# A change to a kernel

A Trainium2 kernel in Tile. Each change is traced through the code before it is run; then its result is given, and at the end why.

## The inputs

From the reference program:

~~~python
D_MODEL = 1024
BATCH = 1
SEQ = 2048
DEPTH = 1
CTX_LEN = 256
GRID_W = 64
ATT_HEADS = 8
ATT_KV_HEADS = 2
ATT_GROUP = ATT_HEADS // ATT_KV_HEADS
ATT_HEAD_DIM = 64
ATT_WIDTH = ATT_HEADS * ATT_HEAD_DIM
ATT_KV_WIDTH = ATT_KV_HEADS * ATT_HEAD_DIM
AXIS_DIM = ATT_HEAD_DIM // 2
ROPE_THETA = 10000.0
Q_BLOCK = 128
HG_HEADS = 4
HG_HEAD_DIM = 128
HG_WIDTH = HG_HEADS * HG_HEAD_DIM
MIX_WIDTH = ATT_WIDTH + HG_WIDTH
CHUNK = 64
D_FF = ((8 * D_MODEL // 3 + 255) // 256) * 256
EPS = 1e-6
IN_SIZES = (ATT_WIDTH, ATT_KV_WIDTH, ATT_KV_WIDTH, HG_WIDTH, HG_WIDTH, HG_WIDTH, HG_WIDTH, HG_WIDTH)
IN_COLS = sum(IN_SIZES)
IN_SPLIT_IDX = tuple(int(v) for v in np.cumsum(IN_SIZES)[:-1])
kernel_name = "hymba_gqa_hgrn2_prefix_dit_block"
_drawn_inputs = setup_inputs
def setup_inputs(seed: int = 0) -> dict:
    key = jax.random.key(seed)
    ks = jax.random.split(key, 17)
    nrm = lambda k, shape, s: jax.random.normal(k, shape, jnp.float32) * s
    return {
        "x": nrm(ks[0], (BATCH, SEQ, D_MODEL), 1.0),
        "c": nrm(ks[1], (BATCH, D_MODEL), 1.0),
        "ctx": nrm(ks[2], (BATCH, CTX_LEN, D_MODEL), 1.0),
        "c_ctx": nrm(ks[3], (D_MODEL,), 1.0),
        "w_mod": nrm(ks[4], (DEPTH, D_MODEL, 6 * D_MODEL), 0.5 * D_MODEL ** -0.5),
        "b_mod": nrm(ks[5], (DEPTH, 6 * D_MODEL), 0.02),
        "g_norm1": 1.0 + nrm(ks[6], (DEPTH, D_MODEL), 0.02),
        "w_in": nrm(ks[7], (DEPTH, D_MODEL, IN_COLS), D_MODEL ** -0.5),
        "g_q": 1.0 + nrm(ks[8], (DEPTH, ATT_HEAD_DIM), 0.02),
        "g_k": 1.0 + nrm(ks[9], (DEPTH, ATT_HEAD_DIM), 0.02),
        "lb_raw": nrm(ks[10], (DEPTH + 1, 2, HG_WIDTH), 0.5),
        "g_hg": 1.0 + nrm(ks[11], (DEPTH, HG_HEAD_DIM), 0.02),
        "w_out": nrm(ks[12], (DEPTH, MIX_WIDTH, D_MODEL), MIX_WIDTH ** -0.5),
        "g_norm2": 1.0 + nrm(ks[13], (DEPTH, D_MODEL), 0.02),
        "w_gu": nrm(ks[14], (DEPTH, D_MODEL, 2 * D_FF), D_MODEL ** -0.5),
        "w_down": nrm(ks[15], (DEPTH, D_FF, D_MODEL), D_FF ** -0.5),
        "g_final": 1.0 + nrm(ks[16], (D_MODEL,), 0.02),
    }
def setup_inputs(seed=0):
    import zlib
    import numpy as np
    out = dict(_drawn_inputs(seed))
    spreads = {}
    factors = {'ctx': 8.0,
     'c_ctx': 7.014,
     'g_norm1': 8.0,
     'g_q': 8.0,
     'g_k': 8.0,
     'lb_raw': 8.0,
     'g_hg': 8.0,
     'g_norm2': 8.0,
     'g_final': 2.861}
    for name, (base, spread) in spreads.items():
        noise = np.random.default_rng([zlib.crc32(name.encode()), seed]).standard_normal(out[name].shape)
        drawn = base * np.exp(spread * noise) if base else spread * noise
        out[name] = __import__('jax').numpy.asarray(drawn.astype(out[name].dtype))
    for name, factor in factors.items():
        out[name] = (out[name] * factor).astype(out[name].dtype)
    return out
~~~

## The kernel

This version passes the check below. Parts that the changes do not touch are left out, as marked.

~~~python
from contextlib import ExitStack
import numpy as np
import concourse.bass as bass
import concourse.tile as tile
from concourse import mybir
from concourse._compat import with_exitstack
F32 = mybir.dt.float32
F32R = mybir.dt.float32r
I32 = mybir.dt.int32
AF = mybir.ActivationFunctionType
ALU = mybir.AluOpType
AX = mybir.AxisListType
P = 128
D = 1024
KT = D // P
# ... lines 16 to 22 left out
NCH = T // P
# ... lines 24 to 27 left out
SP = 1
# ... lines 29 to 53 left out
def block_kernel(ctx: ExitStack, tc: tile.TileContext, a: dict, out: bass.AP, dbg=None):
# ... lines 55 to 57 left out
    def pool(stack, name, bufs=1, space=None, side=None):
        kw = dict(name=name, bufs=bufs, reuse_waits="tile", side=side)
        if space is not None:
            kw["space"] = space
        return stack.enter_context(tc.tile_pool(**kw))
# ... lines 63 to 80 left out
    NHF = NFF // 2
# ... lines 82 to 108 left out
        rw = sp.tile([P, 512], F32, tag=tag, name=f"rw_{name}", **({"bufs": QE} if tag == "qe" else {}))[:32, :P]
# ... lines 110 to 173 left out
    with ExitStack() as st:
# ... lines 175 to 189 left out
        def load_w(pieces):
            i = nchunk[0]
            nchunk[0] += 1
            ws = wst_p.tile([P, KT, 256], F32, tag="wst", name=f"ws{i}")
# ... lines 194 to 211 left out
        with ExitStack() as p1:
            ps_x = pool(p1, "ps_x", 4, PSUM)
            xh = pool(p1, "xh", 2)
            for gr in list(range(1, NTOK // 256)) + [0]:
                if gr == 0:
# ... lines 217 to 219 left out
                    xp2 = pool(p1, "xp3", 2, side="right")
# ... lines 221 to 224 left out
                for j in range(2):
# ... lines 226 to 234 left out
                    nc.vector.tensor_scalar(xt, xt, rs, None, op0=ALU.mult)
                    xs.append(xt)
                if gr == WL[0]:
                    first.append(load_w([(C_K, 256)]))
                if gr == WL[1]:
                    first.append(load_w([(C_HQ, 256)]))
                mo = 2 if gr == 0 else 0
                for kk in range(KT // 2):
                    pt = ps_x.tile([P, 512], F32, tag="t", name=f"xT{gr}_{kk}")
                    for i in range(2):
                        for j, xt in enumerate(xs):
# ... lines 246 to 249 left out
                    for i in range(2):
# ... lines 251 to 255 left out
                        else:
                            nc.vector.tensor_scalar(hh[:, cs], pt[:, cs], modc[:, mo, k:k + 1],
                                                    modc[:, mo + 1, k:k + 1], op0=ALU.mult, op1=ALU.add)
# ... lines 259 to 261 left out
                    (nc.vector if kk == 3 else nc.gpsimd).tensor_tensor(
                        hT[b][1][:, 2 * kk:2 * kk + 2, o:o + 256], hv, f32v(hi), op=ALU.subtract)
        evF = pool(st, "evF", 1, side="right")
        qp = pool(st, "qp", 1, side="right")
        ps_t = pool(st, "ps_t", 2, PSUM)
        ps_q = pool(st, "ps_q", 2, PSUM)
# ... lines 268 to 272 left out
        nc.vector.tensor_scalar(gqk[:, 0, :], gqk[:, 0, :], -ASCALE, None, op0=ALU.mult)
        def mod_chunk(j):
# ... lines 275 to 278 left out
            nc.vector.tensor_scalar(acc, wm[:, 0, :], sc[:, 0, 0:1], None, op0=ALU.mult)
            for k in range(1, KT):
                nc.vector.scalar_tensor_tensor(acc, wm[:, k, :], sc[:, k, 0:1], acc,
                                               op0=ALU.mult, op1=ALU.add)
# ... lines 283 to 289 left out
            nc.vector.tensor_tensor(row, row, pm[:1, :256], op=ALU.add)
            nc.sync.dma_start(modrow[:1, j * 256:(j + 1) * 256], row)
            yield
        def mm_cols(pm, w, b, c0):
            n = sizes[b]
            for k in range(KT):
                for i, (wi, hi) in enumerate(((0, 0), (0, 1), (1, 0))):
# ... lines 297 to 305 left out
        def both(e, pm):
            nc.scalar.activation(e, pm[:, 256:], AF.Copy)
            nc.vector.tensor_tensor(e, e, pm[:, :256], op=ALU.add)
# ... lines 309 to 319 left out
        def jobs_f(h, w):
            t0 = 0
            for b, n in enumerate(sizes):
                ft = evF.tile([P, 512, 2], F32, tag="ft", name=f"ft{h}{b}")
                for d in range(2):
# ... lines 325 to 328 left out
                    nc.vector.tensor_scalar(ft[:, :n, d], ft[:, :n, d], lbc[:, 1, dh:dh + 1],
                                            lbc[:, 0, dh:dh + 1], op0=ALU.mult, op1=ALU.add)
# ... lines 331 to 334 left out
        def tiles_of(ctx_too):
            t = 0
            for b, n in enumerate(sizes):
# ... lines 338 to 349 left out
        def jobs_g(c, w):
            for b, j, t in tiles_of(False):
# ... lines 352 to 357 left out
                nc.vector.tensor_tensor(e3, e3, ghg[:, None, :].to_broadcast([P, 2, P]), op=ALU.mult)
# ... lines 359 to 378 left out
        def qk_side(t, c):
# ... lines 380 to 385 left out
            raw = e[:, n:2 * n]
            src = s_qraw[c, lt * P:(lt + 1) * P, :] if isq else s_kraw[t * P:(t + 1) * P, :]
            nc.sync.dma_start(raw, src)
# ... lines 389 to 393 left out
            nc.scalar.activation(e[:, :n], raw, AF.Square)
            ss = sm.tile([P, 4], F32, tag="ss4", name=f"ss{name}")
            nc.vector.tensor_reduce(ss[:, :nh], hv(e[:, :n]), axis=AX.X, op=ALU.add)
# ... lines 397 to 399 left out
            nc.vector.tensor_tensor(x, hv(raw), rs[:, :, None].to_broadcast([P, nh, 64]), op=ALU.mult)
            nc.vector.tensor_tensor(x, x, gqk[:, 0 if isq else 1, None, :].to_broadcast([P, nh, 64]),
                                    op=ALU.mult)
            if lt is not None:
                y = hv(raw)
                y5 = raw.rearrange("p (h g s d) -> p h g s d", g=2, s=2, d=16)
                x5 = e[:, :n].rearrange("p (h g s d) -> p h g s d", g=2, s=2, d=16)
                sn = cs[:, 1, :].rearrange("p (g s d) -> p g s d", g=2, s=2)
                for g in range(2):
                    for s in range(2):
                        nc.vector.tensor_tensor(
                            y5[:, :, g, s, :], x5[:, :, g, 1 - s, :],
                            sn[:, g, s, :][:, None, :].to_broadcast([P, nh, 16]), op=ALU.mult)
                yield
                nc.gpsimd.tensor_tensor(x, x, cs[:, 0, None, :].to_broadcast([P, nh, 64]), op=ALU.mult)
                nc.vector.tensor_tensor(x, x, y, op=ALU.add)
            yield
            if isq:
                sk = qp.tile([P, 512], F32R, tag="sk", name=f"s{name}", bufs=SK)
                nc.scalar.activation(sk[:, n:], e[:, :n], AF.Copy)
                nc.vector.tensor_tensor(sk[:, :n], e[:, :n], f32v(sk[:, n:]), op=ALU.subtract)
# ... lines 421 to 432 left out
            else:
# ... lines 434 to 436 left out
                nc.vector.tensor_tensor(sk[:, :, 1, :], x, f32v(sk[:, :, 0, :]), op=ALU.subtract)
# ... lines 438 to 447 left out
        def first_maxima():
            early = w_pools[(len(steps) - 2) % 2].tile([P, 2, KT * 256], F32R, tag="wh", name="early")
            k0, kq = early[:, 0, :], early[:, 1, :]
            k1, qa = kq[:, :256], kq[:, 256:768]
            nc.sync.dma_start(f32v(k0), s_k[0][:, :2048])
# ... lines 453 to 458 left out
            for h in range(4):
                for k in range(4):
                    s = bank(h * 4 + k)
                    nc.tensor.matmul(s, qa[:, h * P:(h + 1) * P], k0[:, k * 512:(k + 1) * 512], start=True, stop=True)
# ... lines 463 to 481 left out
        side = []
# ... lines 483 to 485 left out
        def pump(n):
            if mqueue and next(mqueue[0], 0) == 0:
                mqueue.pop(0)
            since[0] += 1
            if side and len(active) < n and since[0] >= SP:
                active.append(side.pop(0))
                since[0] = 0
            for gen in list(active):
                if next(gen, 0) == 0:
# ... lines 495 to 504 left out
        for b in range(4):
            for gen, n in ((kv, 4 if b < 3 else 6), (hq, 2)):
                if b == 3 and gen is hq:
                    next(kv, 0)
                    w = load_w(steps[2][2])
                for _ in range(n):
                    next(gen)
        next(hq, 0)
        side += [qk_side(t, None) for t in range(NTOK // P)]
        order = ExitStack()
        order.enter_context(tc.manual_schedule(engines={mybir.EngineType.PE}))
        for i in range(2, len(steps)):
            f, c, _ = steps[i]
            wn = None
            if i in (3, 4):
                side += [qk_side(t + 2, c0) for t in range(NCH) for c0 in (i - 3,)]
# ... lines 521 to 523 left out
            if i == len(steps) - 2:
# ... lines 525 to 527 left out
                nc.vector.scalar_tensor_tensor(modc[:, 4, :], modc[:, 4, :], 1.0, gcol[:, 1, :],
                                               op0=ALU.add, op1=ALU.mult)
            if i == len(steps) - 1:
                early = first_maxima()
            for n, _ in enumerate(f(c, w)):
                if i == len(steps) - 1 and n > 2:
                    next(early, 0)
# ... lines 535 to 541 left out
        while side or active or mqueue:
            pump(PUMP)
        order.close()
    with ExitStack() as st:
        kvp = pool(st, "kvp", 1, side="right")
        qpl = pool(st, "qpl", 1, side="right")
        sm = pool(st, "sma", 3, side="right")
        pp = pool(st, "pp", 8, side="right")
        op = pool(st, "op", 1, side="right")
        ps_st = pool(st, "ps_st", 3, PSUM, side="right")
        ps_av = pool(st, "ps_av", 1, PSUM, side="right")
        hst = ctx.enter_context(ExitStack())
        hps = ctx.enter_context(ExitStack())
# ... lines 555 to 575 left out
        def later(d, f, *args):
            if d <= 0:
                f(*args)
            else:
                todo.setdefault(now[0] + d, []).append((f, args))
        class Unit:
# ... lines 582 to 604 left out
            def prepare(self):
# ... lines 606 to 613 left out
                if u:
# ... lines 615 to 617 left out
                    nc.gpsimd.tensor_tensor(self.kk, M, C, op=ALU.add)
                    for d in range(2):
                        getattr(nc, QI).tensor_tensor(self.Q[:, 1 - d, :], self.q, F[:, :, d], op=ALU.mult)
# ... lines 621 to 638 left out
            def level(self, pa=None):
# ... lines 640 to 659 left out
                def decayed():
                    nc.gpsimd.tensor_tensor(strided(M2[:], 0, odim), strided(M[:], 0, odim),
                                            strided(Tt[:], 2, [[8, g4], [3, 2], [0, hs]]), op=ALU.mult)
                def queries():
                    x = strided(self.Q[:], 0, [[2 * hs, nb // 2], [512 + hs, 2], [1, hs]])
                    nc.gpsimd.tensor_tensor(x, x, strided(Tt[:], 3, [[4, nb // 2], [-3, 2], [0, hs]]), op=ALU.mult)
                def crossed():
                    nc.gpsimd.tensor_tensor(strided(C[:], hs, idim), strided(M[:], hs, idim),
                                            strided(Tt[:], 1, [[8, g4], [5, 2], [0, hs]]), op=ALU.mult)
# ... lines 669 to 675 left out
            def extend(self, lv):
                while len(self.Ts) <= lv:
# ... lines 678 to 681 left out
                    nc.vector.tensor_reduce(T, self.Ts[l][:, :nb, :].rearrange("p (j s) d -> p j d s", s=2),
                                            axis=AX.X, op=ALU.mult)
                    self.Ts.append(T)
# ... lines 685 to 699 left out
            def forward(self, V, S):
                assert self.kt[0] is not None and S.setdefault('n', 0) == self.u
                S['n'] += 1
                order, S = S, S['t']
# ... lines 704 to 707 left out
                for c in range(self.nch):
                    later(STT[c], self.carry, c, ps, S, order)
            def carry(self, c, ps, S, order):
                if True:
                    g = self.t0 // P + c
                    assert order.setdefault('g', 0) == g
                    order['g'] += 1
                    if g == 0:
                        nc.vector.tensor_copy(S[:, 1, :], ps[:, :P])
                    else:
                        nc.vector.scalar_tensor_tensor(S[:, g + 1, :], S[:, g, :], self.T[:, c, 0:1],
                                                       ps[:, c * P:(c + 1) * P], op0=ALU.mult, op1=ALU.add)
# ... lines 720 to 725 left out
        class Readout:
# ... lines 727 to 734 left out
            def state(self, g, x, coef, add):
                t = self.states[g] = smh.tile([P, P], F32, tag="Sb", name=f"Sb{self.h}_{g}", bufs=8)
                nc.vector.scalar_tensor_tensor(t, x, coef, add, op0=ALU.mult, op1=ALU.add)
# ... lines 738 to 746 left out
            def output(self, u):
# ... lines 748 to 750 left out
                for c in range(3, -1, -1):
# ... lines 752 to 755 left out
                    nc.tensor.matmul(po[:, cs], Q[:, 0, cs], self.states.pop(g), start=False, stop=True)
# ... lines 757 to 769 left out
                later(GATE, nc.gpsimd.tensor_tensor, o3, o3, self.gt, ALU.mult)
                later(8, self.store, self.u, o, po, ss, self.gt)
            def scales(self, ss):
                ms = smh.tile([P, 4], F32, tag="ms", name=f"ms_o{self.h}{self.u}")
                nc.gpsimd.tensor_scalar(ms, ss, 1.0 / P, EPS / QSCALE ** 2, op0=ALU.mult, op1=ALU.add)
                rs = self.rs[id(ss)] = smh.tile([P, 4], F32, tag="rs", name=f"rs_o{self.h}{self.u}")
                nc.gpsimd.tensor_tensor(rs, ms, mhalf[:, :4], op=ALU.pow)
            def store(self, u, o, po, ss, gt):
                h, rs = self.h, self.rs.pop(id(ss))
# ... lines 779 to 782 left out
        class Recurrence:
            def __init__(self):
                self.lanes, self.made, self.ctx = {}, {}, {}
# ... lines 786 to 788 left out
                for h in range(NH):
# ... lines 790 to 797 left out
                    for i in range(4):
                        n = 4 * h + i
                        for d in range(2):
                            self.at(b + KEYS[i][d], self.close, n, d)
# ... lines 802 to 811 left out
                    for u, (c, o) in enumerate(zip(*((CHAIN, OUT) if h < NH - 1 else (CHAIN_LAST, OUT_LAST)))):
                        self.at(b + c, self.chain, h, u + 1)
                        self.at(b + o, self.output, h, u + 1)
            def at(self, x, f, *args):
                self.plan.setdefault(x, []).append((f, args))
            def prepare(self, n):
                self.made[n].prepare()
            def first_decay(self, n):
                self.made[n].extend(1)
            def diagonal(self, n):
                self.made[n].diagonal()
# ... lines 823 to 834 left out
            def close(self, n, d):
                self.made[n].keys(d)
# ... lines 837 to 841 left out
            def forward(self, n):
                self.made[n].forward(self.V[n // 4], self.S[n // 4])
            def readout(self, h):
                self.heads[h] = Readout(h, self.V[h], self.S[h],
                                        {u: self.made[4 * h + u - 1] for u in range(1, 5)}, self.ctx[h])
# ... lines 847 to 851 left out
            def begin(self, r):
                n = self.starts.get(r)
                if n is not None:
                    self.lanes[n % 2] = self.made[n]
                    if n % 4 == 0:
                        self.values(n // 4)
                n = self.starts.get(r + 1)
                if n is not None:
                    self.made[n] = Unit(n // 4, n % 4 + 1)
                    self.made[n].load()
            def decays(self, x):
                r = 2 * (x // NKT)
                for i in range(2):
                    for n, u in list(self.made.items()):
# ... lines 866 to 868 left out
            def step(self, x):
                for f, args in self.plan.pop(x, ()):
                    f(*args)
            def round(self):
# ... lines 873 to 879 left out
                parts = []
                for i, u in live:
                    parts.append(list(u.level(pa[:, i * 256:(i + 1) * 256])))
                    if u.lv == 7:
                        del self.lanes[i]
                for i in range(max(map(len, parts))):
                    for p in parts:
# ... lines 887 to 889 left out
        BATCHES = [[0, 8], [8, 18]]
        ROUNDS = [0, 1]
        EVENTS = [10, 20]
        class Item:
# ... lines 894 to 933 left out
            def scores(self, k):
# ... lines 935 to 945 left out
                if k % 2 and SUMS[p] in "PD":
                    later(ADD[SUMS[p]], self.add, p)
            def add(self, p):
# ... lines 949 to 953 left out
                (nc.gpsimd if SUMS[p] in "PQ" else nc.vector).tensor_tensor(t, a, self.pairs[p], op=ALU.add)
            def products(self, b):
                k0, k1 = BATCHES[b]
                if b == 0:
                    self.av = ps_av.tile([P, 512], F32, tag="av", name=f"av{self.nm}")
                for k in range(k0, k1):
# ... lines 960 to 965 left out
                for p in [p for p in range(k0 // 2, k1 // 2) if SUMS[p] == "."]:
# ... lines 967 to 978 left out
            def finish(self, ps, tag):
# ... lines 980 to 983 left out
                nc.vector.tensor_tensor(oo, self.ot[:, :256], pb[:, :256], op=ALU.mult)
# ... lines 985 to 1032 left out
        def load_wo(k, hf):
            hi, lo = wo[k][0][hf], wo[k][1][hf] = (wide or free).pop(0), free.pop(0)
            nc.sync.dma_start(f32v(lo), s_wo[k, :, hf * 512:(hf + 1) * 512])
        def split_wo(k, hf, eng, lag=0):
            hi, lo = wo[k][0][hf], wo[k][1][hf]
            nc.scalar.activation(hi, f32v(lo), AF.Copy)
            later(lag, eng.tensor_tensor, lo, f32v(lo), f32v(hi), ALU.subtract)
# ... lines 1040 to 1048 left out
        def split_mix(t, src, k0, k1, eng):
            mh, ml = mixed[t][1]
            pv = src.rearrange("p (k t) -> p k t", t=P)
            hv = mh[:, k0:k1, :]
            nc.scalar.activation(hv, pv, AF.Copy)
            eng.tensor_tensor(ml[:, k0:k1, :], pv, f32v(hv), op=ALU.subtract)
        def turn_heads(t, hs, eng, lag=0, ps=ps_h, tag="h"):
            pt = ps.tile([P, 512], F32, tag=tag, name=f"mt{t}_{hs[0]}")
            for i, h in enumerate(hs):
# ... lines 1058 to 1068 left out
        def y_part(t, hf, py, k):
            mh, ml = mixed[t][1]
            for i, (m, w) in enumerate(((mh, 0), (mh, 1), (ml, 0))):
                nc.tensor.matmul(py, m[:, k, :], wo[k][w][hf], start=(k == 0 and i == 0),
                                 stop=(k == KT - 1 and i == 2), skip_group_check=True)
        def y_ahead(k):
            for hf in range(2):
                if k == 0:
                    ahead[hf] = ps_mx.tile([P, 512], F32, tag="x", name=f"y{FIRST}_{hf}")
                y_part(FIRST, hf, ahead[hf], k)
        FIRST, KE, ahead = NCH // 2, 5, {}
# ... lines 1080 to 1084 left out
        for i in range(2 * KE):
            extra[X0].append((load_wo, (i // 2, i % 2)))
            extra.setdefault(X0 + 4 + 2 * i, []).append((split_wo, (i // 2, i % 2, WENG[i], LAGW)))
        extra[X0].insert(3, (load_att, (FIRST, f32v(KS[0][:, :D]))))
        extra[X0].insert(4, (load_heads, (FIRST, range(NH - 1))))
        extra.setdefault(X0 + 10, []).append((turn_first, ()))
        CHUNKS = [-10, -9, -8, -7, -6, -5, -4, -3, -2, -1, 0, 1, 2, 3, 4, 5, 6, 7]
        chunks, loads = {}, {}
        for n in range(1, NIT):
            for c in range(18):
                chunks.setdefault(NKT * (n - 1) + CHUNKS[c], []).append((n, c))
        rec = Recurrence()
        border = ExitStack()
        border.enter_context(tc.manual_schedule(engines={mybir.EngineType.SP, mybir.EngineType.PE, mybir.EngineType.DVE, mybir.EngineType.Activation, mybir.EngineType.Pool}))
# ... lines 1099 to 1105 left out
        rec.begin(0)
# ... lines 1107 to 1109 left out
        for x in range(CHUNKS[0], 0):
            for n, c in chunks.pop(x, ()):
                items[n].chunk(c)
        for x in range(NKT * NIT + 1):
# ... lines 1114 to 1116 left out
            if item is None:
                rec.begin(2 * NIT)
# ... lines 1119 to 1121 left out
                for k in range(KE, KT):
                    for hf in range(2):
                        load_wo(k, hf)
                    if k == KE:
                        gate1 = [f32v(free.pop(0)) for _ in range(2)]
                        for hf in range(2):
                            nc.sync.dma_start(gate1[hf], rows_bcast(modrow[0, 2 * D + hf * 512:2 * D + hf * 512 + 512]))
                for p in range(BATCHES[-1][0] // 2, BATCHES[-1][1] // 2):
                    if SUMS[p] in "EQ":
                        items[-1].add(p)
# ... lines 1132 to 1134 left out
                while todo:
                    for f, args in todo.pop(min(todo)):
# ... lines 1137 to 1152 left out
                border.close()
                hcs.close()
                xg = hp.tile([P, NTOK // P, P], F32, tag="V", name="x1", bufs=2).rearrange("p a b -> p (a b)")
# ... lines 1156 to 1163 left out
            if x == NKT:
                border.close()
                border.enter_context(tc.manual_schedule(engines={mybir.EngineType.PE, mybir.EngineType.DVE, mybir.EngineType.Activation, mybir.EngineType.Pool}))
# ... lines 1167 to 1178 left out
            for m, c in chunks.pop(x, ()):
                items[m].chunk(c)
            for f, args in todo.pop(x, []) + extra.pop(x, []):
                f(*args)
            if k == 6 and n:
                rec.begin(2 * n)
            if k == 12:
                rec.begin(2 * n + 1)
# ... lines 1187 to 1193 left out
            for e, t in enumerate(EVENTS):
                m, r = divmod(x - t, NKT)
                if r or m < 0:
                    continue
                made = rec.round() if e in ROUNDS else iter(())
                next(made, 0)
                for p in range(BATCHES[e][0] // 2, BATCHES[e][1] // 2):
                    if SUMS[p] in "EQ":
                        items[m].add(p)
                items[m].products(e)
                next(made, 0)
                for ahead, u in rec.decays(x) if e == TE else ():
                    u.extend(min(ahead, 7))
                if TE == 9 and e in ROUNDS:
                    for u in rec.lanes.values():
                        u.extend(u.lv)
    with ExitStack() as st:
        sm = pool(st, "smf", 4, side="right")
# ... lines 1212 to 1217 stand in the diff
        raw, V = {}, {}
        serial = [0]
        def slot(pl, dt=F32R):
            serial[0] += 1
            return pl.tile([P, 512], dt, tag="x", name=f"x{serial[0]}")
        def parts(name, src, eng, ph, pl):
            hi, lo = slot(ph), slot(pl)
            nc.scalar.activation(hi, src, AF.Copy)
            if eng is not None:
                eng.tensor_tensor(lo, src, f32v(hi), op=ALU.subtract)
            v = V.setdefault(name, ([], []))
            v[0].append(hi)
            v[1].append(lo)
            return lo
        def project_token(t):
            rw = slice(t * P, (t + 1) * P)
            xn = [t512(f"xn{t}{hf}") for hf in range(2)]
            x1 = [x1s[t % 2][:, hf * 512:(hf + 1) * 512] for hf in range(2)]
            last = (t + 1) % NCH == FIRST
            ss = sm.tile([P, 2], F32, tag="ss2", name=f"ss2_{t}")
            def square(hf, src, dst):
                nc.scalar.activation(dst, src, AF.Square, accum_out=ss[:, hf:hf + 1])
            def norm(src):
                s1 = sm.tile([P, 1], F32, tag="ss", name=f"ss1_{t}")
                nc.vector.tensor_tensor(s1, ss[:, 0:1], ss[:, 1:2], op=ALU.add)
# ... lines 1243 to 1249 stand in the diff
                norm(xn)
            for hf in range(2):
                nc.sync.dma_start(xn[hf], a["x"][0, rw, hf * 512:(hf + 1) * 512])
            for hf in range(2):
                py = ahead.pop(hf, None)
                if py is None:
# ... lines 1256 to 1263 stand in the diff
                    load_mix((t + 1) % NCH)
                    turn_mix((t + 1) % NCH)
            mixed.pop(t)
            if last:
                homes["norm"] = norm_last
            else:
                nc.sync.dma_start(s_x1[rw, :], x1s[t % 2])
                norm(x1)
            return xn
        def normed_block(blk, xns):
            tb = blk % 2
            for k in range(KT):
                pt = (ps1 if blk == 1 else ps0).tile([P, 512], F32, tag="b", name=f"nt{blk}_{k}")
                for j in range(4):
                    o = k % 4 * P
                    nc.tensor.transpose(pt[:, j * P:(j + 1) * P], xns[j][k // 4][:, o:o + P], ident)
                r, kr = divmod(k, KT // 2)
                x = (ol.tile([P, 512], F32, tag="o", name=f"h2{k}", bufs=2) if blk == 0 else
                     slot(vA if blk >= 2 else homes["x"], F32))
                if blk == 1:
                    nc.scalar.activation(x, pt, AF.Identity, scale=modc[:, 4, k:k + 1], bias=modc[:, 5, k:k + 1])
                else:
                    nc.vector.tensor_scalar(x, pt, modc[:, 4, k:k + 1], modc[:, 5, k:k + 1],
                                            op0=ALU.mult, op1=ALU.add)
                if blk < 2:
                    nc.sync.dma_start(s_h2[blk][:, k, :], x)
                else:
                    raw[r, tb, kr] = x
                if blk == 2:
                    parts(("B11", "B21")[r], x, nc.vector if k % 2 else nc.gpsimd, vA, vA)
                if k % 2:
                    yield
        def early_sums():
            for (r, tb), (r0, tb0), (r1, tb1) in (((0, 0), (0, 1), (0, 0)), ((0, 1), (1, 1), (0, 1))):
# ... lines 1298 to 1303 stand in the diff
                    return
        homes = {}
        before = iter(())
        early = iter(())
        for blk in (2, 3, 0, 1):
            xns = []
# ... lines 1310 to 1316 stand in the diff
                    next(before, 0)
                else:
# ... lines 1319 to 1329 stand in the diff
            def diff(x, y):
                t = t512(f"d{serial[0]}_{len(V)}")
                nc.vector.tensor_tensor(t, x, y, op=ALU.subtract)
                return t
            def made(n, x, ph, pl):
                lo = parts(n, x, None, ph, pl)
                if pair == 0:
                    yield 0
                nc.vector.tensor_tensor(lo, x, f32v(V[n][0][-1]), op=ALU.subtract)
            if pair == 0:
                V.clear()
                for tb in range(2):
                    for k in range(KT):
                        raw[k // KH, tb, k % KH] = slot(vA, F32)
                for k in range(KT):
                    nc.sync.dma_start(raw[k // KH, 0, k % KH], s_h2[0][:, k, :])
                    yield 0
                for k in range(KT):
                    nc.sync.dma_start(raw[k // KH, 1, k % KH], s_h2[1][:, k, :])
                    yield from made(("B11", "B21")[k // KH], raw[k // KH, 0, k % KH], vA, vA)
# ... lines 1350 to 1361 stand in the diff
            yield 1
            for k in range(KH):
# ... lines 1364 to 1374 stand in the diff
            yield 1
        order = [j + half * NHF for j in range(NHF) for half in range(2)]
        fetched = {}
        def fetch(pair, ff):
            gu = fetched[pair, ff] = [wraw.tile([P, KT, P], F32, tag=f"w{ab}", name=f"w{pair}_{ff}{ab}")
                                      for ab in range(2)]
            for ab, w in enumerate(gu):
                c0 = ab * DFF + ff * P
                nc.sync.dma_start(w, a["w_gu"][0, :, c0:c0 + P].rearrange("(k p) c -> p k c", p=P))
        ENG = mybir.EngineType
        fixed = ExitStack()
        def fix(*engines):
            fixed.close()
            if engines:
                fixed.enter_context(tc.manual_schedule(engines=set(engines)))
        def hidden(pair, side, made, tail):
            with ExitStack() as d1:
                wva = pool(d1, "wva", 4)
                wsum = pool(d1, "wsum", 4)
                wvb = pool(d1, "wvb", 12)
                if pair:
                    homes["x"] = pool(d1, "hx", 3)
# ... lines 1397 to 1403 stand in the diff
                    out = {}
                    def parts(n, src, eng):
                        hi, lo = (wva.tile([P, H, P], F32R, tag=f"v{ff % 2}", name=f"{n}{x}{nm}") if n in ("A11", "A12") else
                                  wvb.tile([P, H, P], F32R, tag="v", name=f"{n}{x}{nm}") for x in "hl")
                        nc.scalar.activation(hi, src, AF.Copy)
                        eng.tensor_tensor(lo, src, f32v(hi), op=ALU.subtract)
                        out[n] = hi, lo
                    def total(n, x, y, op):
                        t = wsum.tile([P, H, P], F32, tag="s", name=f"{n}{nm}")
                        slow.tensor_tensor(t, x, y, op=op)
                        return t
                    parts("A11", a11, nc.vector)
                    parts("A12", a12, nc.vector)
                    yield out
                    s1 = total("S1", a21, a22, ALU.add)
                    parts("S1", s1, slow)
                    yield out
                    s2 = total("S2", s1, a11, ALU.subtract)
                    parts("S2", s2, nc.vector)
                    yield out
                    s4 = total("S4", a12, s2, ALU.subtract)
                    parts("S4", s4, nc.vector)
                    yield out
                    s3 = total("S3", a11, a21, ALU.subtract)
                    parts("S3", s3, slow)
                    yield out
                    parts("A22", a22, slow)
                    yield out
                def product(acc, w, x, start, stop):
                    for k in range(KH):
                        for i, (wi, xi) in enumerate(((0, 0), (0, 1), (1, 0))):
                            nc.tensor.matmul(acc, w[wi][:, k, :], x[xi][k],
                                             start=(start and k == 0 and i == 0),
                                             stop=(stop and k == KH - 1 and i == 2),
                                             skip_group_check=True)
                begun = {}
                def begin(ff):
                    if (pair, ff) not in fetched:
                        fetch(pair, ff)
                    begun[ff] = weights(ff)
                    begun[ff] = begun[ff], next(begun[ff])
                def first(ff):
                    if ff not in begun:
                        begin(ff)
                    ws, W = begun.pop(ff)
                    A = bank(f"pA{pair}_{ff}", ps0)
                    product(A, W["A11"], V["B11"], True, False)
                    r0 = t512(f"r0{pair}_{ff}")
                    nc.scalar.activation(r0, A, AF.Copy)
                    return ws, W, A, r0
                def second(ff, W, r0):
                    C = bank(f"pC{pair}_{ff}", ps1)
                    product(C, W["A12"], V["B21"], True, True)
                    nc.vector.tensor_tensor(r0, C, r0, op=ALU.add)
                    nc.scalar.activation(r0, r0, AF.Silu)
                def store(n, j, t):
                    nc.sync.dma_start(s_hid[pair][n][j], t)
                if pair:
                    with tc.high_priority():
                        for ff in order[:2]:
                            fetch(pair, ff)
                        begin(order[0])
# ... lines 1466 to 1477 stand in the diff
                    next(before)
                h = {}
                for n, ff in enumerate(order):
                    half, j = divmod(ff, NHF)
                    nm = f"{pair}_{ff}"
                    ws, W, A, r0 = ahead.pop(0)
                    B = bank(f"pB{nm}", ps1)
                    if n == 2 and not pair:
                        fix()
                    if n == NFF - 1:
                        fix(ENG.SP, ENG.PE)
                    if n == NFF - 1:
                        tail()
                    if n:
                        for _ in ws:
# ... lines 1493 to 1518 stand in the diff
                    if n + 1 < NFF and not ahead:
                        ahead.append(first(order[n + 1]))
                    for _ in ws:
# ... lines 1522 to 1529 stand in the diff
                        store("A22", j, r1)
                        (a11, a21), (a12, a22) = h[0], h[1]
                        s3, s2, s4 = (t512(f"s{i}{nm}") for i in "324")
                        nc.gpsimd.tensor_tensor(s3, a11, a21, op=ALU.subtract)
                        store("S3", j, s3)
                        nc.gpsimd.tensor_tensor(a21, a21, a22, op=ALU.add)
                        store("S1", j, a21)
                        nc.gpsimd.tensor_tensor(s2, a21, a11, op=ALU.subtract)
                        store("S2", j, s2)
                        nc.gpsimd.tensor_tensor(s4, a12, s2, op=ALU.subtract)
                        store("S4", j, s4)
                        h = {}
                    if not pair or n > 2:
                        next(side, 0)
                    if n > 2 and n % 5 == 0:
                        next(side, 0)
        quadrant = lambda r, c, j: a["w_down"][0, (r * NHF + j) * P:(r * NHF + j + 1) * P, c * 512:(c + 1) * 512]
        def right_sums():
            for j in range(NHF):
# ... lines 1549 to 1556 left out
                nc.vector.tensor_tensor(b[0, 0], b[0, 1], b[0, 0], op=ALU.subtract)
                nc.sync.dma_start(s_wt["T1"][j], b[0, 0])
                nc.vector.tensor_tensor(b[0, 1], b[1, 1], b[0, 1], op=ALU.subtract)
                nc.sync.dma_start(s_wt["T3"][j], b[0, 1])
                nc.vector.tensor_tensor(b[1, 1], b[1, 1], b[0, 0], op=ALU.subtract)
                nc.sync.dma_start(s_wt["T2"][j], b[1, 1])
                nc.vector.tensor_tensor(b[1, 0], b[1, 0], b[1, 1], op=ALU.subtract)
                nc.sync.dma_start(s_wt["T4"][j], b[1, 0])
                yield
        AHEAD = 5
        plan = [("A11", "B11", "A", True, False, (0, 0)), ("S1", "T1", "B", True, False, (1, 1)),
                ("S2", "T2", "A", False, False, (0, 1)), ("S4", "B22", "B", False, True, (0, 1)),
                ("S3", "T3", "A", False, False, (1, 1)), ("A12", "B21", "C", True, True, (0, 0)),
                ("A22", "T4", "A", False, True, (1, 0))]
# ... lines 1571 to 1582 left out
        def advance(side, n):
            for whole in side:
# ... lines 1585 to 1587 left out
        def down(pair, side, tail):
            with ExitStack() as d2:
# ... lines 1590 to 1597 left out
                def high(i, f):
# ... lines 1599 to 1601 left out
                    hi = slot(vA) if pair == 0 else dw.tile([P, 512], F32R, tag="p", name=f"dh{i}{f}")
                    nc.scalar.activation(hi, f32v(lo), AF.Copy)
                    ready.setdefault(i, []).append((hi, lo))
                def low(i, f):
# ... lines 1606 to 1608 left out
                    nc.vector.tensor_tensor(lo, f32v(lo), f32v(hi), op=ALU.subtract)
# ... lines 1610 to 1620 left out
                def norm(tb, t):
                    s1 = sm.tile([P, 1], F32, tag="ss", name=f"ss1f{pair}{tb}{t}")
                    nc.vector.tensor_tensor(s1, sss[tb, t][:, 0:1], sss[tb, t][:, 1:2], op=ALU.add)
                    return rstd_from(sm, s1, D, 1, f"xf{pair}{tb}{t}")
                def emptied(n, acc, t):
                    tb, cb = plan[n][5]
                    last = n == len(plan) - 1
# ... lines 1628 to 1630 left out
                    nc.vector.tensor_tensor(x, acc, gate2[:, cs], op=ALU.mult)
                    (nc.vector if last or pair else nc.gpsimd).tensor_tensor(y[:, cs], y[:, cs], x, op=ALU.add)
# ... lines 1633 to 1636 left out
                    if n == 4 or n == 5:
                        later.append((n, t))
                    if last:
                        square(1, 0, t)
                        rs = norm(1, t)
                        nc.vector.scalar_tensor_tensor(y[:, :512], y[:, :512], rs, gfin[:, :512],
                                                       op0=ALU.mult, op1=ALU.mult)
                        nc.scalar.activation(y[:, 512:], y[:, 512:], AF.Copy, scale=rs)
                        nc.sync.dma_start(out[0, row(1, t), :], y)
                def finished(n, t):
                    if n == 4:
                        y = ys[1, t][:, 512:]
                        nc.vector.tensor_tensor(y, y, gfin[:, 512:], op=ALU.mult)
                    else:
                        y = ys[0, t]
                        rs = norm(0, t)
                        nc.vector.scalar_tensor_tensor(y, y, rs, gfin, op0=ALU.mult, op1=ALU.mult)
                        nc.sync.dma_start(out[0, row(0, t), :], y)
                def mms(i, t):
# ... lines 1656 to 1658 left out
                    for f, (l, r) in enumerate(((lh, rh), (lh, rl), (ll, rh))):
# ... lines 1660 to 1670 left out
                for i, (n, j) in enumerate(steps):
# ... lines 1672 to 1677 left out
                    if i == 0 and pair:
                        fix(ENG.SP, ENG.DVE, ENG.Activation, ENG.PE)
                    if i == len(steps) - 6:
                        fix(*([ENG.SP] if pair else []))
# ... lines 1682 to 1693 left out
                    if 5 <= i < 13 or i > 14 and not pending and not later:
                        advance(side, 1 + (i % 3 == 0 and i > 13))
# ... lines 1696 to 1699 left out
                    if pending:
                        emptied(*pending.pop(0))
                    elif later:
                        finished(*later.pop(0))
# ... lines 1704 to 1713 left out
        def loads_hidden():
            for ff in order[:2]:
                fetch(0, ff)
# ... lines 1717 to 1740 left out
def kernel(**inputs):
    import concourse.bacc as _bacc
    from concourse.bass_utils import run_bass_kernel_spmd as _run
# ... lines 1744 to 1751 left out
    outs = [nc.dram_tensor(f"out_{i}_dram", s, mybir.dt.from_np(np.dtype(d)), kind="ExternalOutput").ap()
            for i, (s, d) in enumerate(_OUTS)]
# ... lines 1754 to 1757 left out
~~~

## The check

Each version is built for the chip and then run in the instruction-level simulator with its race detector on. The run must end, and the outputs must be finite and agree with the reference within bounds. A version can fail by a data race, a semaphore race, a deadlock, NaN or inf, wrong values, a read of memory that it has not written, or a refusal by the build. The simulator fills memory that was never written with NaN and refuses most reads of bytes that still belong to an earlier tile. Tile gives a tile its slot at its first write; tiles of one tag take their slots in the order in which the code first writes them, while other ready work may be reordered; a deadlock over slots is found when the kernel is built.

## Change 1, to the kernel above

~~~diff
--- before.py
+++ after.py
@@ -1212,6 +1212,7 @@
         pool(st, "padf", side="right").tile([P, 32], F32, name="padf")
         vA = pool(st, "vA", 8 * KT // 2, side="right")
         tmp = pool(st, "tmp", 10, side="right")
+        vT = pool(st, "vT", 4, side="right")
         ps0 = pool(st, "ps0", 4, PSUM, "right")
         t512 = lambda n: tmp.tile([P, 512], F32, tag="x", name=n)
         KH = KT // 2
@@ -1243,7 +1244,11 @@
                 rs = rstd_from(sm, s1, D, 1, f"x2_{t}")
                 for hf in range(2):
                     nc.vector.tensor_scalar(xn[hf], src[hf], rs, None, op0=ALU.mult)
+            def empty(hf, py):
+                nc.vector.tensor_tensor(x1[hf], py, gate1[hf], op=ALU.mult)
+                nc.vector.tensor_tensor(xn[hf] if last else x1[hf], x1[hf], xn[hf], op=ALU.add)
             def norm_last():
+                empty(1, py)
                 for hf in range(2):
                     nc.sync.dma_start(s_x1[rw, hf * 512:(hf + 1) * 512], xn[hf])
                     square(hf, xn[hf], slot(homes["x"], F32))
@@ -1256,8 +1261,8 @@
                     py = ps_mx.tile([P, 512], F32, tag="x", name=f"y{t}_{hf}")
                     for k in range(KT):
                         y_part(t, hf, py, k)
-                nc.vector.tensor_tensor(x1[hf], py, gate1[hf], op=ALU.mult)
-                nc.vector.tensor_tensor(xn[hf] if last else x1[hf], x1[hf], xn[hf], op=ALU.add)
+                if not last or hf == 0:
+                    empty(hf, py)
                 if not last:
                     square(hf, x1[hf], xn[hf])
                 if hf == 0 and t != FIRST and not last:
@@ -1298,6 +1303,13 @@
                 for k in range(KH):
                     nc.vector.tensor_tensor(raw[r, tb, k], raw[r0, tb0, k], raw[r1, tb1, k], op=ALU.subtract)
                     yield k == KH - 1
+        def early_parts():
+            yield from early_sums()
+            for k in range(2):
+                parts("T1", raw[0, 0, k], nc.vector, vT, vT)
+            for k in range(2):
+                nc.vector.tensor_tensor(raw[0, 0, k], raw[1, 1, k], raw[0, 0, k], op=ALU.subtract)
+            yield True
         def phase(gen):
             for whole in gen:
                 if whole:
@@ -1310,7 +1322,8 @@
             for j in range(4):
                 if blk * 4 + j == FIRST - 1:
                     turn = ctx.enter_context(ExitStack())
-                    turn.enter_context(tc.manual_schedule(engines={mybir.EngineType.SP, mybir.EngineType.Activation}))
+                    turn.enter_context(tc.manual_schedule(engines={mybir.EngineType.SP, mybir.EngineType.Activation, mybir.EngineType.DVE,
+                                                                 mybir.EngineType.PE, mybir.EngineType.Pool}))
                 xns.append(project_token(blk * 4 + j))
                 if j < 2:
                     next(before, 0)
@@ -1319,11 +1332,11 @@
                     phase(early)
             before = normed_block(blk, xns)
             if blk == 3:
-                early = early_sums()
+                early = early_parts()
         hps.close()
         hst.close()
         wraw = pool(st, "wraw", 2, side="right")
-        vB = pool(st, "vB", 6 * KH, side="right")
+        vB = pool(st, "vB", 6 * KH - 4, side="right")
         ps1 = pool(st, "ps1", 4, PSUM, "right")
         bank = lambda n, p: p.tile([P, 512], F32, tag="b", name=n)
         def build(pair):
@@ -1350,12 +1363,13 @@
                 for _ in early_sums():
                     yield 0
             T1 = [raw.pop((0, 0, k)) for k in range(KH)]
-            for t in T1:
-                yield from made("T1", t, vB, vB)
+            k0 = 2 if pair else 0
+            for k, t in enumerate(T1[k0:]):
+                yield from made("T1", t, *[vT if k0 + k < 2 else vB] * 2)
             yield 1
             T2 = T1
-            for k, t in enumerate(T1):
-                nc.vector.tensor_tensor(t, raw[1, 1, k], t, op=ALU.subtract)
+            for k, t in enumerate(T1[k0:]):
+                nc.vector.tensor_tensor(t, raw[1, 1, k0 + k], t, op=ALU.subtract)
                 yield 0
             for t in T2:
                 yield from made("T2", t, vB, vB)
@@ -1364,11 +1378,17 @@
                 yield from made("B22", raw.pop((1, 1, k)), vB, vB)
             yield 1
             T4 = []
-            for k in range(KH):
+            if pair:
+                T4.append(diff(raw.pop((1, 0, 0)), T2.pop(0)))
+                for k in range(KH):
+                    yield from made("T3", raw.pop((0, 1, k)), vA, vA)
+                yield 1
+            for k in range(pair, KH):
                 T4.append(diff(raw.pop((1, 0, k)), T2.pop(0)))
                 yield 0
-            for k in range(KH):
-                yield from made("T3", raw.pop((0, 1, k)), vA, vA)
+            if not pair:
+                for k in range(KH):
+                    yield from made("T3", raw.pop((0, 1, k)), vA, vA)
             yield 1
             for t in T4:
                 yield from made("T4", t, vA, vA)
@@ -1397,7 +1417,7 @@
                     homes["h"] = pool(d1, "hr")
                 def weights(ff):
                     nm = f"{pair}_{ff}"
-                    slow = nc.vector if pair and ff == 0 else nc.gpsimd
+                    slow = nc.vector if pair and ff in order[:2] else nc.gpsimd
                     g, u = fetched.pop((pair, ff))
                     H = KT // 2
                     a11, a12, a21, a22 = g[:, :H], g[:, H:], u[:, :H], u[:, H:]
@@ -1466,12 +1486,13 @@
                     homes.pop("norm")()
                     with tc.high_priority():
                         begin(order[1])
-                    turn.close()
-                    fix(ENG.PE)
                 ahead = []
                 with tc.high_priority():
                     for ff in order[:2]:
                         ahead.append(first(ff))
+                        if pair:
+                            next(ahead[0][0])
+                            phase(made)
                         second(ff, *ahead[-1][1::2])
                 if pair:
                     next(before)
@@ -1493,26 +1514,41 @@
                             pass
                     if n > 1:
                         second(ff, W, r0)
-                    phase(made)
-                    next(ws, 0)
+                    opening = pair and n == 0
+                    if not opening:
+                        phase(made)
+                        next(ws, 0)
                     product(B, W["S1"], V["T1"], True, False)
                     r4 = t512(f"r4{nm}")
+                    if opening:
+                        phase(made)
+                        next(ws)
                     nc.scalar.activation(r4, B, AF.Copy)
                     next(before, 0)
-                    phase(made)
-                    next(ws, 0)
+                    if not opening:
+                        phase(made)
+                        next(ws, 0)
                     product(A, W["S2"], V["T2"], False, False)
                     r1 = t512(f"r1{nm}") if n or not pair else homes["h"].tile([P, 512], F32, name=f"r1{nm}")
                     nc.scalar.activation(r1, A, AF.Copy)
-                    phase(made)
-                    next(ws, 0)
+                    if opening:
+                        next(ws)
+                        phase(made)
+                        next(ws)
+                    else:
+                        phase(made)
+                        next(ws, 0)
                     product(B, W["S4"], V["B22"], False, True)
                     next(before, 0)
                     nc.vector.tensor_tensor(r1, B, r1, op=ALU.add)
                     nc.scalar.activation(r1, r1, AF.Silu)
+                    if opening:
+                        begin(order[2])
                     phase(made)
                     next(ws, 0)
                     product(A, W["S3"], V["T3"], False, False)
+                    if opening:
+                        phase(made)
                     nc.vector.tensor_tensor(r4, A, r4, op=ALU.add)
                     nc.gpsimd.tensor_tensor(r1, r1, r4, op=ALU.mult)
                     phase(made)
@@ -1522,8 +1558,8 @@
                         pass
                     product(A, W["A22"], V["T4"], False, True)
                     nc.vector.tensor_tensor(r0, A, r0, op=ALU.mult)
-                    if n == 0 and pair:
-                        fix()
+                    if opening:
+                        turn.close()
                     h[half] = r0, r1
                     store(("A11", "A12")[half], j, r0)
                     if half:
~~~

### Trace

1. Hunks in order.
- Pool `vT`: 4 tiles of [P,512], tag "x", right side.
- `empty`: the gate multiply and add of a token half become a function. For the last token (t = 7) half 1 moves into `norm_last`, touching `py`, `gate1`, `x1`, `xn`.
- `early_parts`: splits T1 for k = 0, 1 into `vT`, and forms T2 for k = 0, 1 in place.
- `turn` now fixes SP, Activation, DVE, PE and Pool.
- `vB` goes from 24 to 20 tiles.
- `build`: T1 and T2 skip k < 2 for pair 1. T4's first difference comes before T3, the other three after.
- `slow` is the vector engine for both `order[:2]`.
- `turn.close()` moves from before the first products to the end of trip n = 0. `fix(ENG.PE)` goes.
- Phases and weight steps are moved in the opening trip, with an early `begin(order[2])`.

2. Do the `vT` and `vB` counts hold? T1 k = 0, 1 takes 4 tiles in `vT`. T1 k = 2, 3 takes 4, T2 takes 8 and B22 takes 8, which is 20 = `6 * KH - 4`. Pair 0 sends k < 2 to `vT` by `vT if k0 + k < 2 else vB`. The list order of `V["T1"]` is k = 0, 1, then 2, 3, so it matches `x[xi][k]`. These counts agree.

3. Does `early_parts` run after its sources? `early` is set after blk 3. `phase(early)` runs at j = 2, 3 of blk 0 (T1 sums, T3 sums) and at j = 2 of blk 1 (the new part), before t = 7 opens `turn`. T2 = `raw[1, 1, k]` minus the T1 tile, after T1's split has read it. `build(1)` subtracts only from `T1[k0:]`, k = 2, 3, so nothing is subtracted twice.

4. Are the opening trip's weights and activations made in time? `begin` yields A11/A12. The two `next(ahead[0][0])` give S1, S2 of ff 0. In trip 0, `next(ws)` gives S4, then S3, then A22, each before its product. Phases: 1 (T1) and 2 (T2) before the loop, 3 (B22) after product S1, 4 (d0 and T3) after S2, 5 (d1..d3) before product S3, 6 (T4 splits) after it, before A22. Every key exists when used.

5. `begin(order[2])`: NFF = 22, NHF = 11, order = 0, 11, 1, ... ff = 1 takes tag `v1`, as ff = 11 did. Those four tiles are last read by `first(11)` and `second(11)`, emitted earlier. The raw weights of ff 0 have been read through A22. No cycle arises here.

6. `vA` for T3: 32 tiles, 16 raw plus 16 for B11/B21. At T3, raw[1,1] has released 4 and d0 has released raw[0,0,0] and raw[1,0,0], so 6 are free. T3 needs 8 in pairs, and each k returns a raw[0,1,k]. Before k = 3 the supply is 6 + 3 = 9, so 8 fit. That explains the split around T3.

7. The deferred `empty(1, py)` runs after `hps.close()` and `hst.close()`. `py` comes from `ps_mx`. The lines that create `ps_mx`, and those that give the pools of `free` and `x1s`, are left out, and the Trainium skill does not say how a tile is released against a closed pool. This stays an open risk, not a finding.

8. How many `tmp` tiles are live under the wider manual order? `tmp` has 10 slots, one tag. `project_token` returns `xn`, two tiles, and blk 1 keeps four tokens, so 8 are held by `xns` until `normed_block(1)` transposes them. `xns[j][k // 4]` shows half 0 is read by k = 0..3 and half 1 by k = 4..7. The generator yields on odd k, so `next(before)` number 2 frees the half 0 tiles and number 4 the half 1 tiles.

9. Could `next(before)` run before `hidden`? blk 1 writes `slot(homes["x"], F32)`, and the printed line that sets `homes["x"]` is inside `hidden` for pair 1. So number 1 is the call after the two `second` calls, number 2 follows the r4 copy, number 3 follows product S4, and number 4 comes in trip n = 1.

10. First writes of `tmp` in code order: r0 of ff 0 and r0 of ff 11 give 8 + 2 = 10, full. r4 is next. The Activation queue holds on it, while PE goes on to the transposes of k = 2, 3; ps1 has banks, because C0, C1, nt0 and nt1 are evacuated earlier. Half 0 goes back, 4 slots. r4 passes. r1 uses `homes["h"]`.

11. d0 (phase 4) takes the second of the four, d1 the third, d2 the fourth. Live then: 4 of half 1, r0, r0 of ff 11, r4, d0, d1, d2 = 10. d3 asks for an eleventh.

12. Who can give it a slot?
- Half 1 needs the transposes of k = 6, 7, on PE in trip 1, behind `product(A, W["A22"], V["T4"], ...)`. That product needs the T4 splits, d3 included.
- r4 is last read by Pool's `r1, r1, r4`, after `nc.vector.tensor_tensor(r4, A, r4, ...)`, which follows d3 on DVE.
- d0..d2 are last read by T4's low-part subtraction, also after d3 on DVE.
- r0 of ff 0 is read by its store, after the A22 product, and again in trip 1. r0 of ff 11 is used in trip 1.

All of them come after d3.

13. Is DVE order really fixed there? `turn` lists `EngineType.DVE` and closes only `if opening:` after the A22 product and the r0 multiply. Phase 5 and the r4 add both lie inside. With the old lines `turn.close()` and `fix(ENG.PE)`, DVE was free: T3, product S3 and the r4 add could go ahead of d3 and release r4. The old code had the same eleven tiles, and that freedom resolved it. Now d3 waits for a slot whose release stands behind d3 in its own engine's order.

14. Does any other line release one? `next(side, 0)` needs `n > 2` for pair 1, `tail()` needs the last trip, and stores of `tmp` tiles come after the A22 product. None does.

15. Weighing: the slot cycle at d3 holds on every schedule, because DVE and PE are both in code order. The access after the closed pools is only possible trouble. A cycle over tile slots is found at build, ahead of any numerical result. The forecast is a deadlock on `tmp`, at the fourth T4 difference of pair 1.

Verdict before the run: it deadlocks (chance of passing: 13 in 100).

### Result

The version passed the check.

## Why change 1 passed

A near version deadlocked:

~~~text
DeadlockException: Deadlock detected!
Tile x72_19943 (needed by I-19945, InstTensorTensor from kernel.py::1351) is waiting for a slot of tag 'x' of pool 'vA' (bufs=32); all of that tag's slots are held by x10_18528, x11_18530, x12_18531, x13_18627, x14_18629, x15_18630, x16_18638, x17_18640, x18_18641, x19_18649, x1_18495, x20_18651, x21_18652, x22_18660, x23_18662, x24_18663, x28_18956, x2_18497, x3_18498, x4_18506, x5_18508, x65_19930, x66_19931, x67_19934, x68_19935, x69_19938, x6_18509, x70_19939, x71_19942, x7_18517, x8_18519, x9_18520.
[cut]
~~~

From that version to this one:

~~~diff
--- before.py
+++ after.py
@@ -1380,8 +1380,9 @@
             T4 = []
             if pair:
+                T4.append(diff(raw.pop((1, 0, 0)), T2.pop(0)))
                 for k in range(KH):
                     yield from made("T3", raw.pop((0, 1, k)), vA, vA)
                 yield 1
-            for k in range(KH):
+            for k in range(pair, KH):
                 T4.append(diff(raw.pop((1, 0, k)), T2.pop(0)))
                 yield 0
~~~

The rule is Tile's slot rule, given by the code and the near version's message: a slot comes free only after its tile's last access, and under `turn` the vector engine keeps code order.

The place that the message names is T3 of pair 1 in `vA`, which has 32 slots. B11 and B21 hold 16. After B22 has consumed `raw[1,1]`, 4 slots are free. T3 writes eight tiles, and each finished pair gives back one `raw[0,1,k]`.

In the near version that supplies 4 + 3 = 7 before the last low part, whose subtraction alone could release `raw[0,1,3]`. The message lists exactly this: x72, an InstTensorTensor, waits while 32 tiles hold the slots. Seven are x65 to x71; the other 25 likely are the 16 B tiles, four of `raw[1,0]`, four T2 sources and `raw[0,1,3]`. The differences that would free `raw[1,0]` and the T2 sources stood after T3 in the vector order.

The added `T4.append(diff(raw.pop((1, 0, 0)), T2.pop(0)))` ahead of T3 releases two more, so 9 are available for 8.

The differences also fit in `tmp`: the fourth `next(before)` frees the last `xn` tiles before d1.

On a chip. No chip run of this version is shown, and a pass in the simulator leaves that open.

The trace in hindsight. Step 9 is the false one. It counts one `next(before)` after the two `second` calls. The hunk's twelve old lines start at `homes.pop("norm")()` and end with one `next(before)`; the listing prints a further `next(before)` directly after that range and before `h = {}`. There are two calls, so number 3 follows the r4 copy and number 4 follows product S4, both in trip 0.

Recount for `tmp`: 8 + 2 = 10 at both r0 tiles; number 2 returns four before the loop, leaving 6; r4 makes 7, d0 makes 8; number 4 returns four more, leaving 4; d1 to d3 make 7. No eleventh tile is requested.

What steps 10 to 12 and 15 build on that count falls with it, as do step 13's claims that the old code had the same eleven tiles and needed free vector order, and that d3 now waits. Step 13 is right that `turn` fixes the vector order through the r4 add, and the facts in step 14 hold; they do no harm, because no eleventh tile is asked for. Step 12's claim that the k = 6, 7 transposes sit in trip 1 was never checked against that line. Step 6 was right: its 9 for 8 is what the near version lacks.

To carry over. When a change fixes an engine's order, count tile slots at each first write, placing every generator call that releases tiles by joining the printed lines with the hunk's line range, so that no adjacent call is lost.
